# Two-layer transformer trunk: three attention branches, gated mixing, squared-ReLU MLP

A Trainium2 kernel in Tile, and a series of changes to it. Each change is traced through the code, then its result is given.

Each of two layers runs `mixer` and then `mlp` on 256 tokens held as two 128-row tiles `xs`. `mixer` projects the transposed activations, runs differential attention, plain attention and latent attention with rotary parts, mixes the three outputs through sigmoid gates, and adds the normalised projection back to `xs`; `mlp` does the same with a squared ReLU. Weights arrive on the sync queue through `raws`, and `split` turns them into high and low float32r halves in `whi` and `wlo`, so `mm3` forms each product with three accumulating matmuls. Activations rotate through the `slab`, `gates`, `work` and `small` pools, and PSUM results through `pacc`, `pmm` and `ptr`. Tracked reads and writes order the engines, and a tile waits at its first write until its tag has a free slot.

## The inputs

The reference program's inputs, by name, type and shape:

~~~text
x: float32 [1, 256, 1024]
positions: int32 [1, 256]
rel_bias: float32 [32, 8]
norm_mix_pre: float32 [2, 1024]
norm_mix_post: float32 [2, 1024]
norm_mlp_pre: float32 [2, 1024]
norm_mlp_post: float32 [2, 1024]
w_in: float32 [2, 1024, 6560]
diff_lambda: float32 [2, 4, 64]
diff_subln: float32 [2, 128]
mla_q_norm: float32 [2, 256]
mla_w_uq: float32 [2, 256, 768]
mla_kv_norm: float32 [2, 128]
mla_w_ukv: float32 [2, 128, 1024]
w_branch: float32 [2, 3, 512, 1024]
w_out: float32 [2, 1024, 1024]
w_up: float32 [2, 1024, 4096]
w_down: float32 [2, 4096, 1024]
~~~

## The kernel

This version passes the check below.

~~~python
import math
from contextlib import ExitStack
import concourse.bass as bass
import concourse.tile as tile
from concourse import mybir
from concourse.masks import make_identity
from concourse._compat import with_exitstack
F32 = mybir.dt.float32
BF16 = mybir.dt.bfloat16
F32R = mybir.dt.float32r
I32 = mybir.dt.int32
AF = mybir.ActivationFunctionType
OP = mybir.AluOpType
D = 1024
S = 256
DEPTH = 2
KT = D // 128
EPS = 1e-6
NEG = -1e30
D_FF = 4096
OFF = dict(dq=0, dk=512, dv=1024, mq=1536, mk=2048, mv=2560, c=3072, g=3488)
CW = 416
MAGIC = 12582912.0
PI_PARTS = (3.140625, 0.00096893310546875, -1.2814998626708984e-06, 1.979060471057892e-09,
            5.115907697472721e-12)
SIN_COEF = (1.0, -0.1666666716337204, 0.008333330973982811, -0.00019840845197904855,
            2.7524476990947733e-06, -2.3874981991411914e-08)
BUCKET_START = tuple(range(17)) + (21, 27, 35, 46, 59, 77, 99, 128, 166, 216)
@with_exitstack
def trunk(ctx: ExitStack, tc: tile.TileContext, x, positions, rel_bias, norm_mix_pre, norm_mix_post,
          norm_mlp_pre, norm_mlp_post, w_in, diff_lambda, diff_subln, mla_q_norm, mla_w_uq,
          mla_kv_norm, mla_w_ukv, w_branch, w_out, w_up, w_down, onehot, inv_freq, out):
    nc = tc.nc
    PSUM = bass.MemoryType.PSUM
    consts = ctx.enter_context(tc.tile_pool(name="consts", bufs=1))
    raws = ctx.enter_context(tc.tile_pool(name="raws", bufs=4))
    whi = ctx.enter_context(tc.tile_pool(name="whi", bufs=6))
    wlo = ctx.enter_context(tc.tile_pool(name="wlo", bufs=6))
    slab = ctx.enter_context(tc.tile_pool(name="slab", bufs=20))
    gpool = ctx.enter_context(tc.tile_pool(name="gates", bufs=8))
    work = ctx.enter_context(tc.tile_pool(name="work", bufs=9))
    small = ctx.enter_context(tc.tile_pool(name="small", bufs=4))
    dram = ctx.enter_context(tc.tile_pool(name="dram", bufs=1, space=bass.MemoryType.DRAM))
    p_acc = ctx.enter_context(tc.tile_pool(name="pacc", bufs=4, space=PSUM))
    p_mm = ctx.enter_context(tc.tile_pool(name="pmm", bufs=2, space=PSUM))
    p_tr = ctx.enter_context(tc.tile_pool(name="ptr", bufs=2, space=PSUM))
    def slab_tile(shape, name):
        return slab.tile(shape, F32, tag="slab", name=name)
    def slab_r(name):
        return slab.tile([128, 2, 2, 256], F32R, tag="slab", name=name)
    def work_tile(name, n=512):
        return work.tile([128, n], F32, tag="work", name=name)
    def acc_tile(name):
        return p_acc.tile([128, 512], F32, tag="acc", name=name)
    def mm_tile(name):
        return p_mm.tile([128, 512], F32, tag="mm", name=name)
    def tr_tile(name):
        return p_tr.tile([128, 512], F32, tag="tr", name=name)
    def small_tile(name, n=2, bufs=4):
        return small.tile([128, n], F32, tag=name, name=name, bufs=bufs)
    xs = [consts.tile([128, D], F32, name=f"x{t}") for t in range(2)]
    for t in range(2):
        nc.sync.dma_start(xs[t], x[0, t * 128:(t + 1) * 128, :])
    ident = consts.tile([128, 128], F32, name="ident")
    make_identity(nc, ident[:])
    halves = consts.tile([128, 8], F32, name="halves")
    nc.gpsimd.memset(halves, -0.5)
    n_rows = 16 + 16 + 4 + 2 + 2
    rows = consts.tile([n_rows, 128], F32, name="rows")
    nc.scalar.dma_start(rows[0:16], norm_mix_pre.rearrange("l (k p) -> (l k) p", p=128))
    nc.scalar.dma_start(rows[16:32], norm_mlp_pre.rearrange("l (k p) -> (l k) p", p=128))
    nc.scalar.dma_start(rows[32:36], mla_q_norm.rearrange("l (k p) -> (l k) p", p=128))
    nc.scalar.dma_start(rows[36:38], mla_kv_norm)
    nc.scalar.dma_start(rows[38:40], diff_subln)
    junk = consts.tile([128, 512], BF16, name="junk")
    cols = consts.tile([128, n_rows], F32, name="cols")
    def setup_cols():
        p = tr_tile("pcols")
        nc.tensor.transpose(p[:, :n_rows], rows[:], ident[:n_rows, :n_rows])
        nc.vector.tensor_copy(cols, p[:, :n_rows])
    def rpow(o, v, n):
        nc.gpsimd.tensor_tensor(o, v, halves[:, :n], op=OP.pow)
    def split(dst_hi, dst_lo, src):
        nc.scalar.activation(dst_hi, src, AF.Copy)
        nc.vector.tensor_tensor(dst_lo, src, dst_hi.bitcast(F32), op=OP.subtract)
    def chunk(src, nk, c, name, parts=None):
        n = nk * c
        raw = raws.tile([128, 1024], F32, tag="raw", name=f"raw_{name}")
        rv = raw[:, :n].rearrange("p (k c) -> p k c", k=nk)
        nc.sync.dma_start(rv, src)
        hi = whi.tile([128, 1024], F32R, tag="hi", name=f"hi_{name}")
        lo = wlo.tile([128, 1024], F32R, tag="lo", name=f"lo_{name}")
        if parts is None:
            split(hi[:, :n], lo[:, :n], raw[:, :n])
        else:
            at = 0
            for v in parts(raw):
                m = v.shape[1] * v.shape[2]
                o = [t[:, at:at + m].rearrange("p (a b) -> p a b", a=v.shape[1]) for t in (hi, lo)]
                split(o[0], o[1], v)
                at += m
        return [(hi[:, k * c:(k + 1) * c], lo[:, k * c:(k + 1) * c]) for k in range(nk)]
    def wslice(w2d, k0, nk, c0, c):
        return w2d[k0 * 128:(k0 + nk) * 128, c0:c0 + c].rearrange("(k p) c -> p k c", p=128)
    def load_t(w2d, c0, c, name, kts=KT):
        nk = 1024 // c
        r = []
        for k0 in range(0, kts, nk):
            r += chunk(wslice(w2d, k0, nk, c0, c), nk, c, f"{name}_{k0}")
        return r
    def load_f(w2d, c0, name, kts=KT):
        r = []
        for k0 in range(0, kts, 4):
            r += chunk(wslice(w2d, k0, 4, c0, 256), 4, 256, f"{name}_{k0}")
        return [[(h[:, b * 128:(b + 1) * 128], l[:, b * 128:(b + 1) * 128]) for h, l in r] for b in range(2)]
    def mm3(ps, stat, mov, first, last):
        (sh, sl), (mh, ml) = stat, mov
        nc.tensor.matmul(ps, sh, mh, start=first, stop=False)
        nc.tensor.matmul(ps, sh, ml, start=False, stop=False)
        nc.tensor.matmul(ps, sl, mh, start=False, stop=last)
    def mm_group(ps, stats, movs):
        n = len(stats)
        for i in range(n):
            mm3(ps, stats[i], movs[i], i == 0, i == n - 1)
    def toks(act, t):
        return [(h[:, t * 128:(t + 1) * 128], l[:, t * 128:(t + 1) * 128]) for h, l in act]
    def new_act(name):
        return [slab_r(f"{name}{p}") for p in range(4)]
    def act_views(tiles):
        return [(tiles[k // 2][:, 0, k % 2, :], tiles[k // 2][:, 1, k % 2, :]) for k in range(KT)]
    def transpose_in(tiles, t, wcol):
        for half in range(2):
            p = tr_tile("pin")
            for j in range(4):
                k = half * 4 + j
                nc.tensor.transpose(p[:, j * 128:(j + 1) * 128], xs[t][:, k * 128:(k + 1) * 128], ident[:])
            for j in range(4):
                k = half * 4 + j
                hi = tiles[k // 2][:, 0, k % 2, t * 128:(t + 1) * 128]
                lo = tiles[k // 2][:, 1, k % 2, t * 128:(t + 1) * 128]
                src = p[:, j * 128:(j + 1) * 128]
                nc.scalar.activation(hi, src, AF.Copy, scale=cols[:, wcol + k:wcol + k + 1])
                nc.vector.scalar_tensor_tensor(lo, src, cols[:, wcol + k:wcol + k + 1], hi.bitcast(F32),
                                               op0=OP.mult, op1=OP.subtract)
    def mean_square(t, ms):
        parts = small_tile("msp", 2)
        for h in range(2):
            nc.scalar.activation(junk, xs[t][:, h * 512:(h + 1) * 512], AF.Square, scale=1.0 / 32.0,
                                 accum_out=parts[:, h:h + 1])
        nc.vector.tensor_scalar(ms, parts[:, 0:1], parts[:, 1:2], EPS, op0=OP.add, op1=OP.add)
    def order_after(i, before):
        tc.add_manual_dep(i.ins, before.ins.name,
                          mybir.DependencyInfo(mybir.DependencyClass.NoSync, mybir.DependencyReason.DATA),
                          reason="issue order of one engine")
    def load_post(w, l, before):
        t = slab_tile([128, D], "wpost")
        row = w[l]
        i = nc.scalar.dma_start(t, bass.AP(tensor=row.tensor, offset=row.offset, ap=[[0, 128], [1, D]]))
        order_after(i, before)
        return t
    def post_norm(t, ps2, wpost, eps_col):
        parts = small_tile("pnp", 2)
        yw = slab_tile([128, D], "yw")
        for h in range(2):
            nc.scalar.activation(junk, ps2[h][:], AF.Square, scale=1.0 / 32.0, accum_out=parts[:, h:h + 1])
            nc.vector.tensor_tensor(yw[:, h * 512:(h + 1) * 512], ps2[h][:],
                                    wpost[:, h * 512:(h + 1) * 512], op=OP.mult)
        v = small_tile("pnv", 1)
        nc.vector.tensor_scalar(v, parts[:, 0:1], parts[:, 1:2], EPS if eps_col is None else eps_col,
                                op0=OP.add, op1=OP.add)
        q = small_tile("pnq", 1)
        rpow(q, v, 1)
        for h in range(2):
            s = slice(h * 512, (h + 1) * 512)
            nc.vector.scalar_tensor_tensor(xs[t][:, s], yw[:, s], q[:, 0:1], xs[t][:, s],
                                           op0=OP.mult, op1=OP.add)
    bias = consts.tile([128, 9, 256], F32, name="bias")
    rope_c = consts.tile([128, 2, 32], F32, name="rope_c")
    rope_s = consts.tile([128, 2, 32], F32, name="rope_s")
    lam = consts.tile([128, DEPTH], F32, name="lam")
    subc = consts.tile([128, DEPTH], F32, name="subc")
    def setup_bias():
        oh = work_tile("oh", 256)[:32]
        nc.gpsimd.dma_start(oh, onehot)
        tab = consts.tile([32, 8], F32, name="tab")
        nc.gpsimd.dma_start(tab, rel_bias)
        p = tr_tile("pbias")
        nc.tensor.matmul(p[:8, :256], tab[:], oh[:], start=True, stop=True)
        cb = work_tile("cb", 384)[:9]
        nc.gpsimd.memset(cb[:, 0:127], NEG)
        nc.gpsimd.memset(cb[:, 127:384], 0.0)
        nc.vector.tensor_copy(cb[:8, 127:383], p[:8, :256])
        scr = dram.tile([9, 384], F32, name="scr")
        nc.gpsimd.dma_start(scr, cb)
        a = scr[:]
        nc.gpsimd.dma_start(bias, bass.AP(tensor=a.tensor, offset=a.offset,
                                          ap=[[1, 128], [384, 9], [1, 256]]))
    def setup_rope():
        pi = consts.tile([128, 2], I32, name="posi")
        nc.gpsimd.dma_start(pi, positions.rearrange("o (t p) -> p (o t)", p=128))
        fr = consts.tile([128, 16], F32, name="freq")
        nc.gpsimd.dma_start(fr, bass.AP(tensor=inv_freq.tensor, offset=inv_freq.offset, ap=[[0, 128], [1, 16]]))
        pf = consts.tile([128, 2], F32, name="posf")
        nc.vector.tensor_copy(pf, pi)
        def rt(name):
            return work_tile(name, 64).rearrange("p (t j f) -> p t j f", t=2, j=2)
        ang, k, z, y, d = rt("ang"), rt("rk"), rt("rz"), rt("ry"), rt("rd")
        V = nc.vector
        for t in range(2):
            for j in range(2):
                V.tensor_scalar(ang[:, t, j, :], fr, pf[:, t:t + 1], None, op0=OP.mult)
        V.tensor_scalar(k[:, :, 0, :], ang[:, :, 0, :], 1.0 / math.pi, MAGIC, op0=OP.mult, op1=OP.add)
        V.tensor_scalar(k[:, :, 1, :], ang[:, :, 1, :], 1.0 / math.pi, 0.5, op0=OP.mult, op1=OP.add)
        V.tensor_scalar(k[:, :, 1, :], k[:, :, 1, :], MAGIC, None, op0=OP.add)
        V.tensor_scalar(k, k, MAGIC, None, op0=OP.subtract)
        V.tensor_scalar(d, k, 0.5, MAGIC, op0=OP.mult, op1=OP.add)
        V.tensor_scalar(d, d, MAGIC, 2.0, op0=OP.subtract, op1=OP.mult)
        V.tensor_tensor(d, k, d, op=OP.subtract)
        V.tensor_tensor(d, d, d, op=OP.mult)
        V.tensor_scalar(d, d, -2.0, 1.0, op0=OP.mult, op1=OP.add)
        V.tensor_scalar(k[:, :, 1, :], k[:, :, 1, :], 0.5, None, op0=OP.subtract)
        for c in PI_PARTS:
            V.scalar_tensor_tensor(ang, k, -c, ang, op0=OP.mult, op1=OP.add)
        V.tensor_tensor(z, ang, ang, op=OP.mult)
        V.tensor_scalar(y, z, SIN_COEF[5], SIN_COEF[4], op0=OP.mult, op1=OP.add)
        for c in SIN_COEF[3::-1]:
            V.tensor_tensor(y, y, z, op=OP.mult)
            V.tensor_scalar(y, y, c, None, op0=OP.add)
        V.tensor_tensor(y, y, ang, op=OP.mult)
        V.tensor_tensor(y, y, d, op=OP.mult)
        V.tensor_copy(rope_c[:, :, 0:16], y[:, :, 1, :])
        V.tensor_copy(rope_c[:, :, 16:32], y[:, :, 1, :])
        V.tensor_scalar(rope_s[:, :, 0:16], y[:, :, 0, :], -1.0, None, op0=OP.mult)
        V.tensor_copy(rope_s[:, :, 16:32], y[:, :, 0, :])
    def setup_lam():
        lv = work_tile("lamv")
        nc.gpsimd.dma_start(lv, bass.AP(tensor=diff_lambda.tensor, offset=diff_lambda.offset,
                                        ap=[[0, 128], [1, DEPTH * 256]]))
        v4 = lv.rearrange("p (g two d) -> p g two d", two=2, d=64)
        pr = work_tile("lamp", 256)
        pv = pr.rearrange("p (g d) -> p g d", d=64)
        nc.vector.tensor_tensor(pv, v4[:, :, 0, :], v4[:, :, 1, :], op=OP.mult)
        dots = consts.tile([128, 2 * DEPTH], F32, name="dots")
        nc.vector.tensor_reduce(dots, pv, axis=mybir.AxisListType.X, op=OP.add)
        nc.scalar.activation(dots, dots, AF.Exp)
        for l in range(DEPTH):
            li = 0.8 - 0.6 * math.exp(-0.3 * l)
            nc.vector.tensor_scalar(lam[:, l:l + 1], dots[:, 2 * l:2 * l + 1], dots[:, 2 * l + 1:2 * l + 2], li,
                                    op0=OP.subtract, op1=OP.add)
            nc.vector.tensor_scalar(subc[:, l:l + 1], cols[:, 38 + l:39 + l], -(1.0 - li), None, op0=OP.mult)
    last_exp = [None]
    def softmax(ps, brow, tag):
        e = work_tile(f"e{tag}", 384)
        nm = small_tile("nm", 2, 6)
        sm = small_tile("sm", 2, 6)
        for qt, (c0, c1) in enumerate(((0, 128), (128, 384))):
            row = bias[:, brow, 0:c1 - c0]
            back = bass.AP(tensor=row.tensor, offset=row.offset + c1 - c0 - 1, ap=[row.ap[0], [-1, c1 - c0]])
            nc.vector.tensor_tensor_reduce(out=e[:, c0:c1], in0=ps[:, c0:c1], in1=back,
                                           scale=-1.0, scalar=3e38, op0=OP.add, op1=OP.min,
                                           accum_out=nm[:, qt:qt + 1])
            last_exp[0] = nc.scalar.activation(e[:, c0:c1], e[:, c0:c1], AF.Exp, bias=nm[:, qt:qt + 1],
                                               scale=-1.0, accum_out=sm[:, qt:qt + 1])
        return e, sm
    def scores(q, k):
        ps = acc_tile("sc")
        nc.tensor.matmul(ps[:, 0:128], q[:, 0:128], k[:, 0:128], start=True, stop=True)
        nc.tensor.matmul(ps[:, 128:384], q[:, 128:256], k, start=True, stop=True)
        return ps
    def transpose_p(p):
        ps = tr_tile("ppt")
        for j in range(3):
            nc.tensor.transpose(ps[:, j * 128:(j + 1) * 128], p[:, j * 128:(j + 1) * 128], ident[:])
        pt = work_tile("pt", 384)
        nc.scalar.activation(pt, ps[:, :384], AF.Copy)
        return pt
    def normalize_p(e, sm):
        rs = small_tile("rs", 2, 6)
        nc.vector.reciprocal(rs, sm)
        nc.vector.tensor_scalar(e[:, 0:128], e[:, 0:128], rs[:, 0:1], None, op0=OP.mult)
        nc.vector.tensor_scalar(e[:, 128:384], e[:, 128:384], rs[:, 1:2], None, op0=OP.mult)
    def av_f(ps, pt, v0, v1):
        nc.tensor.matmul(ps, v0, pt[:, 0:256], start=True, stop=False)
        nc.tensor.matmul(ps[:, 128:256], v1, pt[:, 256:384], start=False, stop=True)
    tiles = new_act("h")
    w_next = None
    def mixer(l, tiles):
        act = act_views(tiles)
        win = w_in[l]
        ms = small_tile("ms", 2, 2)
        rr = small_tile("rr", 2, 2)
        epst = small_tile("epst", 2, 2)
        rb = consts.tile([128, 256], F32, tag="rb", name="rb", bufs=1)
        wc = []
        for k0 in range(0, KT, 2):
            wc += chunk(wslice(win, k0, 2, OFF['c'], CW), 2, CW, f"c{l}_{k0}")
        pcs = []
        for t in range(2):
            transpose_in(tiles, t, l * KT)
            pc = mm_tile("pc")
            mm_group(pc[:, :CW], toks(act, t), wc)
            pcs.append(pc)
            mean_square(t, ms[:, t:t + 1])
            if l == 0 and t == 0:
                pass
        rpow(rr, ms, 2)
        nc.vector.tensor_scalar(epst, ms, EPS, None, op0=OP.mult)
        cq = slab_r("cq")
        ckv = slab_r("ckv")
        rope = work.tile([128, 2, 9, 32], F32, tag="rope", name="rope", bufs=1)
        cns = []
        for t in range(2):
            pc = pcs[t]
            cs = small_tile("cs", 2)
            nc.scalar.activation(junk[:, 0:256], pc[:, 0:256], AF.Square, scale=1.0 / 16.0, accum_out=cs[:, 0:1])
            nc.scalar.activation(junk[:, 256:384], pc[:, 256:384], AF.Square, scale=128.0 ** -0.5,
                                 accum_out=cs[:, 1:2])
            cv = small_tile("cv", 2)
            nc.vector.tensor_scalar(cv, cs, epst[:, t:t + 1], None, op0=OP.add)
            cr = small_tile("cr", 2)
            rpow(cr, cv, 2)
            cn = work_tile("cn", 384)
            nc.scalar.activation(cn[:, 0:256], pc[:, 0:256], AF.Copy, scale=cr[:, 0:1])
            nc.vector.tensor_scalar(cn[:, 256:384], pc[:, 256:384], cr[:, 1:2], None, op0=OP.mult)
            nc.vector.tensor_scalar(rope[:, t, 8, :], pc[:, 384:416], rr[:, t:t + 1], None, op0=OP.mult)
            cns.append(cn)
        prb = tr_tile("prb")
        for t in range(2):
            nc.tensor.transpose(prb[:, t * 128:(t + 1) * 128], rr[:, t:t + 1].to_broadcast([128, 128]), ident[:])
        nc.vector.tensor_copy(rb, prb[:, :256])
        rb2 = rb[:, None, :].to_broadcast([128, 2, 256])
        def v_proj(off, name):
            w = load_t(win, off, 512, f"{name}{l}")
            v = slab_tile([128, 2, 512], name)
            for t in range(2):
                ps = mm_tile(f"p{name}")
                mm_group(ps[:], toks(act, t), w)
                nc.scalar.activation(v[:, t, :], ps[:], AF.Copy, scale=rr[:, t:t + 1])
            return v
        def qk_proj(off_q, off_k, p, scale, name):
            r = slab_tile([128, 2, 2, 256], f"{name}{p}")
            for j, off in ((0, off_q), (1, off_k)):
                w = load_f(win, off + p * 256, f"{name}{l}{p}{j}")
                ps = mm_tile(f"p{name}")
                for b in range(2):
                    mm_group(ps[:, b * 256:(b + 1) * 256], w[b], act)
                nc.vector.scalar_tensor_tensor(r[:, j], ps.rearrange("p (b s) -> p b s", b=2),
                                               scale if j == 0 else 1.0, rb2, op0=OP.mult, op1=OP.mult)
            return r
        def latents():
            for t in range(2):
                cn = cns[t]
                p = tr_tile("pcn")
                for j in range(3):
                    nc.tensor.transpose(p[:, j * 128:(j + 1) * 128], cn[:, j * 128:(j + 1) * 128], ident[:])
                for j, (dst, b, col) in enumerate(((cq, 0, 32 + 2 * l), (cq, 1, 33 + 2 * l), (ckv, 0, 36 + l))):
                    hi = dst[:, 0, b, t * 128:(t + 1) * 128]
                    lo = dst[:, 1, b, t * 128:(t + 1) * 128]
                    src = p[:, j * 128:(j + 1) * 128]
                    nc.scalar.activation(hi, src, AF.Copy, scale=cols[:, col:col + 1])
                    nc.vector.scalar_tensor_tensor(lo, src, cols[:, col:col + 1], hi.bitcast(F32),
                                                   op0=OP.mult, op1=OP.subtract)
        dv = v_proj(OFF['dv'], "dv")
        dqk = [qk_proj(OFF['dq'], OFF['dk'], p, 0.125, "dqk") for p in range(2)]
        if l == 0:
            setup_bias()
            setup_lam()
            setup_rope()
        latents()
        o_a = []
        for p in range(2):
            ot = slab_r(f"oa{p}")
            o_a.append(ot)
            for hh in range(2):
                h = 2 * p + hh
                es = []
                for c in range(2):
                    ps = scores(dqk[p][c * 64:(c + 1) * 64, 0, hh, :], dqk[p][c * 64:(c + 1) * 64, 1, hh, :])
                    es.append(softmax(ps, h, c))
                (e1, s1), (e2, s2) = es
                ratio = small_tile("ratio", 2)
                nc.vector.reciprocal(ratio, s2)
                nc.vector.scalar_tensor_tensor(ratio, ratio, lam[:, l:l + 1], s1, op0=OP.mult, op1=OP.mult)
                se = small_tile("se", 2)
                nc.gpsimd.tensor_tensor(se, s1, s1, op=OP.mult)
                nc.gpsimd.tensor_scalar(se, se, EPS, None, op0=OP.mult)
                for qt, sl in ((0, slice(0, 128)), (1, slice(128, 384))):
                    nc.vector.scalar_tensor_tensor(e1[:, sl], e2[:, sl], ratio[:, qt:qt + 1], e1[:, sl],
                                                   op0=OP.mult, op1=OP.subtract)
                pt = transpose_p(e1)
                po = tr_tile("pod")
                vs = slice(h * 128, (h + 1) * 128)
                nc.tensor.matmul(po[:, 0:128], pt[:, 0:128], dv[:, 0, vs], start=True, stop=True)
                nc.tensor.matmul(po[:, 128:256], pt[:, 128:256], dv[:, 0, vs], start=True, stop=False)
                nc.tensor.matmul(po[:, 128:256], pt[:, 256:384], dv[:, 1, vs], start=False, stop=True)
                os_ = work_tile("os", 256)
                ss = small_tile("ss", 2)
                for qt in range(2):
                    nc.scalar.activation(os_[:, qt * 128:(qt + 1) * 128], po[:, qt * 128:(qt + 1) * 128], AF.Square,
                                         scale=128.0 ** -0.5, accum_out=ss[:, qt:qt + 1])
                nc.gpsimd.tensor_tensor(ss, ss, se, op=OP.add)
                sr = small_tile("sr", 2)
                rpow(sr, ss, 2)
                for qt in range(2):
                    nc.vector.tensor_scalar(os_[:, qt * 128:(qt + 1) * 128], po[:, qt * 128:(qt + 1) * 128],
                                            sr[:, qt:qt + 1], None, op0=OP.mult)
                pt2 = tr_tile("pot")
                for qt in range(2):
                    nc.tensor.transpose(pt2[:, qt * 128:(qt + 1) * 128], os_[:, qt * 128:(qt + 1) * 128], ident[:])
                hi, lo = ot[:, 0, hh, :], ot[:, 1, hh, :]
                nc.scalar.activation(hi, pt2[:, :256], AF.Copy, scale=subc[:, l:l + 1])
                nc.vector.scalar_tensor_tensor(lo, pt2[:, :256], subc[:, l:l + 1], hi.bitcast(F32),
                                               op0=OP.mult, op1=OP.subtract)
        mv = v_proj(OFF['mv'], "mv")
        mqk = [qk_proj(OFF['mq'], OFF['mk'], p, 128.0 ** -0.5, "mqk") for p in range(2)]
        o_b = []
        for p in range(2):
            ot = slab_r(f"ob{p}")
            o_b.append(ot)
            po = acc_tile("pob")
            for hh in range(2):
                h = 2 * p + hh
                e, sm = softmax(scores(mqk[p][:, 0, hh, :], mqk[p][:, 1, hh, :]), 4 + h, 0)
                normalize_p(e, sm)
                pt = transpose_p(e)
                vs = slice(h * 128, (h + 1) * 128)
                av_f(po[:, hh * 256:(hh + 1) * 256], pt, mv[:, 0, vs], mv[:, 1, vs])
            split_out(ot, po)
        uq = []
        for k in range(2):
            uq += chunk(mla_w_uq[l][k * 128:(k + 1) * 128, :].rearrange("p (o c) -> p o c", o=1), 1, 768, f"uq{l}{k}",
                        lambda raw: [raw[:, :768].rearrange("p (h c) -> p h c", c=96)[:, :, 0:64],
                                     raw[:, :768].rearrange("p (h c) -> p h c", c=96)[:, :, 64:96]])
        (ukv,) = chunk(mla_w_ukv[l].rearrange("p (o c) -> p o c", o=1), 1, 1024, f"ukv{l}",
                       lambda raw: [raw.rearrange("p (h c) -> p h c", c=128)[:, :, 0:64],
                                    raw.rearrange("p (h c) -> p h c", c=128)[:, :, 64:128]])
        acq = [(cq[:, 0, j, :], cq[:, 1, j, :]) for j in range(2)]
        akv = [(ckv[:, 0, 0, :], ckv[:, 1, 0, :])]
        sc = 96.0 ** -0.5
        lqk = {}
        def sub(pairs, c0, c):
            return [(h[:, c0:c0 + c], lo[:, c0:c0 + c]) for h, lo in pairs]
        prq = mm_tile("prq")
        for t in range(2):
            mm_group(prq[:, t * 256:(t + 1) * 256], toks(acq, t), sub(uq, 512, 256))
        nc.scalar.activation(rope[:, :, 0:8, :], prq.rearrange("p (t h c) -> p t h c", t=2, c=32), AF.Copy)
        rot = work.tile([128, 2, 9, 32], F32, tag="rot", name="rot", bufs=1)
        for t in range(2):
            ca = rope_c[:, t, None, :].to_broadcast([128, 9, 32])
            s0 = rope_s[:, t, None, 0:16].to_broadcast([128, 9, 16])
            s1 = rope_s[:, t, None, 16:32].to_broadcast([128, 9, 16])
            nc.gpsimd.tensor_tensor(rot[:, t, :, 0:16], rope[:, t, :, 16:32], s0, op=OP.mult)
            nc.gpsimd.tensor_tensor(rot[:, t, :, 16:32], rope[:, t, :, 0:16], s1, op=OP.mult)
            nc.gpsimd.tensor_tensor(rope[:, t], rope[:, t], ca, op=OP.mult)
            nc.gpsimd.tensor_tensor(rot[:, t], rot[:, t], rope[:, t], op=OP.add)
        vl = slab_tile([128, 2, 512], "vl")
        for t in range(2):
            pv = mm_tile("pvl")
            mm_group(pv[:], toks(akv, t), sub([ukv], 512, 512))
            nc.scalar.activation(vl[:, t, :], pv[:], AF.Copy)
        prt = tr_tile("prt")
        for t in range(2):
            for g in range(2):
                nc.tensor.transpose(prt[:, g * 256 + t * 128:g * 256 + (t + 1) * 128],
                                    rot[:, t, 4 * g:4 * g + 4, :].rearrange("p h c -> p (h c)"), ident[:])
        prk = tr_tile("prk")
        for t in range(2):
            nc.tensor.transpose(prk[:32, t * 128:(t + 1) * 128], rot[:, t, 8, :], ident[:])
        qr = work_tile("qr")
        nc.scalar.activation(qr, prt[:], AF.Copy, scale=sc)
        kr = work_tile("kr", 256)
        nc.vector.tensor_copy(kr[:32], prk[:32, 0:256])
        o_c = []
        for p in range(2):
            g = p
            for par in range(2):
                lqk[g, par] = slab_tile([128, 2, 2, 256], f"lqk{g}{par}")
            pq = mm_tile("pqn")
            for j in range(2):
                mm_group(pq[:, j * 256:(j + 1) * 256], sub(uq, (2 * g + j) * 128, 128), acq)
            pk = mm_tile("pkn")
            for j in range(2):
                mm_group(pk[:, j * 256:(j + 1) * 256], sub([ukv], (2 * g + j) * 128, 128), akv)
            for par in range(2):
                qv = pq[par * 64:(par + 1) * 64].rearrange("p (j s) -> p j s", j=2)
                kv = pk[par * 64:(par + 1) * 64].rearrange("p (j s) -> p j s", j=2)
                nc.scalar.activation(lqk[g, par][0:64, 0], qv, AF.Copy, scale=sc)
                nc.vector.tensor_copy(lqk[g, par][0:64, 1], kv)
            for i in range(4):
                nc.vector.tensor_copy(lqk[g, i % 2][64:96, 0, i // 2, :],
                                      qr[32 * i:32 * i + 32, g * 256:(g + 1) * 256])
            for par in range(2):
                nc.vector.tensor_copy(lqk[g, par][64:96, 1], kr[:32, None, 0:256].to_broadcast([32, 2, 256]))
            ot = slab_r(f"oc{p}")
            o_c.append(ot)
            po = acc_tile("poc")
            for hh in range(2):
                pts = []
                for par in range(2):
                    h = 4 * p + 2 * hh + par
                    qk = lqk[p, par]
                    e, sm = softmax(scores(qk[0:96, 0, hh, :], qk[0:96, 1, hh, :]), 8, par)
                    normalize_p(e, sm)
                    pts.append((h, transpose_p(e)))
                for par in range(2):
                    h, pt = pts[par]
                    vs = slice(h * 64, (h + 1) * 64)
                    av_f(po[par * 64:(par + 1) * 64, hh * 256:(hh + 1) * 256], pt, vl[:, 0, vs], vl[:, 1, vs])
            split_out(ot, po)
        sig_after = last_exp[0]
        branches = [[(o[j // 2][:, 0, j % 2, :], o[j // 2][:, 1, j % 2, :]) for j in range(4)] for o in (o_a, o_b, o_c)]
        mixed = new_act("mixed")
        for d in range(4):
            gs = []
            for b in range(3):
                w = load_f(win, OFF['g'] + b * D + d * 256, f"g{l}{b}{d}")
                pg = mm_tile("pg")
                for j in range(2):
                    mm_group(pg[:, j * 256:(j + 1) * 256], w[j], act)
                gt = gpool.tile([128, 2, 256], F32, tag="g", name="g")
                nc.vector.tensor_tensor(gt, pg.rearrange("p (b s) -> p b s", b=2), rb2, op=OP.mult)
                gs.append(gt)
            m = None
            for b in range(3):
                i = nc.scalar.activation(gs[b][:], gs[b][:], AF.Sigmoid)
                order_after(i, sig_after)
                w = load_f(w_branch[l, b], d * 256, f"br{l}{b}{d}", kts=4)
                pb = acc_tile("pb")
                for j in range(2):
                    mm_group(pb[:, j * 256:(j + 1) * 256], w[j], branches[b])
                r = work_tile("br")
                nc.vector.tensor_tensor(r, pb[:], gs[b].rearrange("p b s -> p (b s)"), op=OP.mult)
                if m is None:
                    m = r
                else:
                    nc.gpsimd.tensor_tensor(m, m, r, op=OP.add)
            mv_ = m.rearrange("p (b s) -> p b s", b=2)
            nc.scalar.activation(mixed[d][:, 0], mv_, AF.Copy)
            nc.vector.tensor_tensor(mixed[d][:, 1], mv_, mixed[d][:, 0].bitcast(F32), op=OP.subtract)
        wpost = load_post(norm_mix_post, l, sig_after)
        mact = act_views(mixed)
        out_proj(w_out[l], mact, KT, f"wo{l}", wpost, [None, None])
    def split_out(ot, po):
        v = po.rearrange("p (b s) -> p b s", b=2)
        nc.scalar.activation(ot[:, 0], v, AF.Copy)
        nc.vector.tensor_tensor(ot[:, 1], v, ot[:, 0].bitcast(F32), op=OP.subtract)
    def acc_rows(accs, acts, w, k, t, first, last):
        for h in range(2):
            wh = (w[0][:, h * 512:(h + 1) * 512], w[1][:, h * 512:(h + 1) * 512])
            mm3(accs[t][h][:], toks([acts], t)[0], wh, first, last)
    def out_proj(w2d, act, kts, name, wpost, eps_cols):
        accs = [[acc_tile(f"po{t}{h}") for h in range(2)] for t in range(2)]
        held = []
        for k in range(kts):
            (w,) = chunk(wslice(w2d, k, 1, 0, D), 1, D, f"{name}_{k}")
            if k < kts - 4:
                for t in range(2):
                    acc_rows(accs, act[k], w, k, t, k == 0, False)
            else:
                held.append((k, w))
        for t in range(2):
            for k, w in held:
                acc_rows(accs, act[k], w, k, t, False, k == kts - 1)
            post_norm(t, accs[t], wpost, eps_cols[t])
    def mlp(l, tiles):
        act = act_views(tiles)
        ms = small_tile("ms2", 2, 2)
        ep = small_tile("ep", 2, 2)
        GN = D_FF // 512
        wu = w_up[l]
        us = {}
        relus = []
        def up(g):
            us[g] = [slab_r(f"u{p}") for p in range(2)]
            if g == 0:
                w = load_t(wu, 0, 512, f"up{l}")
                for t in range(2):
                    transpose_in(tiles, t, 16 + l * KT)
                    ps = mm_tile("pu")
                    mm_group(ps[:], toks(act, t), w)
                    r = work_tile("r")
                    relus.append(nc.scalar.activation(r, ps[:], AF.Relu))
                    nc.gpsimd.tensor_tensor(r, r, r, op=OP.mult)
                    pt = tr_tile("put")
                    for j in range(4):
                        nc.tensor.transpose(pt[:, j * 128:(j + 1) * 128], r[:, j * 128:(j + 1) * 128], ident[:])
                    for p in range(2):
                        hi = us[g][p][:, 0, :, t * 128:(t + 1) * 128]
                        lo = us[g][p][:, 1, :, t * 128:(t + 1) * 128]
                        src = pt[:, p * 256:(p + 1) * 256].rearrange("p (b s) -> p b s", b=2)
                        nc.scalar.activation(hi, src, AF.Copy)
                        nc.vector.tensor_tensor(lo, src, hi.bitcast(F32), op=OP.subtract)
                    mean_square(t, ms[:, t:t + 1])
                return
            for p in range(2):
                w = load_f(wu, g * 512 + p * 256, f"up{l}{g}{p}")
                ps = mm_tile("pu")
                for j in range(2):
                    mm_group(ps[:, j * 256:(j + 1) * 256], w[j], act)
                r = work_tile("r")
                nc.scalar.activation(r, ps[:], AF.Relu)
                rv = r.rearrange("p (b s) -> p b s", b=2)
                hi, lo = us[g][p][:, 0], us[g][p][:, 1]
                nc.scalar.activation(hi, rv, AF.Square)
                nc.gpsimd.tensor_tensor(r, r, r, op=OP.mult)
                nc.vector.tensor_tensor(lo, rv, hi.bitcast(F32), op=OP.subtract)
        accs = []
        held = []
        wd = w_down[l]
        def down(g):
            if not accs:
                accs.extend([acc_tile(f"pd{t}{h}") for h in range(2)] for t in range(2))
            for j in range(4):
                k = g * 4 + j
                (w,) = chunk(wslice(wd, k, 1, 0, D), 1, D, f"wd{l}_{k}")
                a = (us[g][j // 2][:, 0, j % 2, :], us[g][j // 2][:, 1, j % 2, :])
                if g < GN - 1:
                    for t in range(2):
                        acc_rows(accs, a, w, k, t, k == 0, False)
                else:
                    held.append((k, w, a))
        up(0)
        nc.vector.tensor_tensor(ep, ms, ms, op=OP.mult)
        nc.vector.tensor_scalar(ep, ep, EPS, None, op0=OP.mult)
        wpost = load_post(norm_mlp_post, l, relus[0])
        for g in range(1, GN):
            up(g)
            down(g - 1)
        down(GN - 1)
        for t in range(2):
            for k, w, a in held:
                acc_rows(accs, a, w, k, t, False, k == D_FF // 128 - 1)
            post_norm(t, accs[t], wpost, ep[:, t:t + 1])
            if l == DEPTH - 1:
                for h in range(2):
                    nc.sync.dma_start(out[0, t * 128:(t + 1) * 128, h * 512:(h + 1) * 512],
                                      xs[t][:, h * 512:(h + 1) * 512])
    setup_cols()
    for l in range(DEPTH):
        if l:
            tiles = new_act("h")
        mixer(l, tiles)
        tiles = new_act("h2")
        mlp(l, tiles)
_INS = ['x', 'positions', 'rel_bias', 'norm_mix_pre', 'norm_mix_post', 'norm_mlp_pre', 'norm_mlp_post',
        'w_in', 'diff_lambda', 'diff_subln', 'mla_q_norm', 'mla_w_uq', 'mla_kv_norm', 'mla_w_ukv',
        'w_branch', 'w_out', 'w_up', 'w_down']
def kernel(**inputs):
    import numpy as _np
    import concourse.bacc as _bacc
    import concourse.tile as _tile
    from concourse import mybir as _mybir
    from concourse.bass_utils import run_bass_kernel_spmd as _run
    onehot = _np.zeros((32, 256), _np.float32)
    for i in range(256):
        onehot[max(b for b, s in enumerate(BUCKET_START) if s <= i), i] = 1.0
    inv_freq = _np.float32(10000.0) ** (-_np.arange(16, dtype=_np.float32) * _np.float32(2.0) / _np.float32(32.0))
    nc = _bacc.Bacc("TRN2", target_bir_lowering=False, num_devices=1)
    arrays, args = {}, []
    for name in _INS + ['onehot', 'inv_freq']:
        a = {'onehot': onehot, 'inv_freq': inv_freq}.get(name)
        if a is None:
            a = _np.ascontiguousarray(inputs[name])
        arrays[f"in_{name}_dram"] = a
        args.append(nc.dram_tensor(f"in_{name}_dram", a.shape, _mybir.dt.from_np(a.dtype), kind="ExternalInput").ap())
    args.append(nc.dram_tensor("out_0_dram", (1, S, D), F32, kind="ExternalOutput").ap())
    with _tile.TileContext(nc, schedule_with_timeline_sim=True) as tc:
        trunk(tc, *args)
    r = _run(nc, [arrays], core_ids=[0])
    return r.results[0]["out_0_dram"]
~~~

## The check

Each version is built for the chip and then run in the instruction-level simulator with its race detector on. The run must end, and the outputs must be finite and agree with the reference within bounds. A version can fail by a data race (a PSUM bank conflict among them), a semaphore race, a deadlock, NaN or inf, wrong values, a read of memory that it has not written, or a refusal by the build. The simulator fills memory that was never written with NaN and refuses most reads of bytes that still belong to an earlier tile. Tile gives a tile its slot at its first write; tiles of one tag take their slots in the order in which the code first writes them, while other ready work may be reordered; a deadlock over slots is found when the kernel is built.

## Change 1, to the kernel above

~~~diff
--- before.py
+++ after.py
@@ -36,9 +36,11 @@
     raws = ctx.enter_context(tc.tile_pool(name="raws", bufs=4))
     whi = ctx.enter_context(tc.tile_pool(name="whi", bufs=6))
     wlo = ctx.enter_context(tc.tile_pool(name="wlo", bufs=6))
-    slab = ctx.enter_context(tc.tile_pool(name="slab", bufs=20))
+    slab = ctx.enter_context(tc.tile_pool(name="slab", bufs=14))
+    souts = ctx.enter_context(tc.tile_pool(name="souts", bufs=6))
     gpool = ctx.enter_context(tc.tile_pool(name="gates", bufs=8))
-    work = ctx.enter_context(tc.tile_pool(name="work", bufs=9))
+    work = ctx.enter_context(tc.tile_pool(name="work", bufs=7))
+    prep = ctx.enter_context(tc.tile_pool(name="prep", bufs=3))
     small = ctx.enter_context(tc.tile_pool(name="small", bufs=4))
     dram = ctx.enter_context(tc.tile_pool(name="dram", bufs=1, space=bass.MemoryType.DRAM))
     p_acc = ctx.enter_context(tc.tile_pool(name="pacc", bufs=4, space=PSUM))
@@ -48,8 +50,12 @@
         return slab.tile(shape, F32, tag="slab", name=name)
     def slab_r(name):
         return slab.tile([128, 2, 2, 256], F32R, tag="slab", name=name)
+    def out_r(name):
+        return souts.tile([128, 2, 2, 256], F32R, tag="souts", name=name)
     def work_tile(name, n=512):
         return work.tile([128, n], F32, tag="work", name=name)
+    def prep_tile(name, n=512):
+        return prep.tile([128, n], F32, tag="prep", name=name)
     def acc_tile(name):
         return p_acc.tile([128, 512], F32, tag="acc", name=name)
     def mm_tile(name):
@@ -319,7 +325,7 @@
             nc.vector.tensor_scalar(cv, cs, epst[:, t:t + 1], None, op0=OP.add)
             cr = small_tile("cr", 2)
             rpow(cr, cv, 2)
-            cn = work_tile("cn", 384)
+            cn = prep_tile("cn", 384)
             nc.scalar.activation(cn[:, 0:256], pc[:, 0:256], AF.Copy, scale=cr[:, 0:1])
             nc.vector.tensor_scalar(cn[:, 256:384], pc[:, 256:384], cr[:, 1:2], None, op0=OP.mult)
             nc.vector.tensor_scalar(rope[:, t, 8, :], pc[:, 384:416], rr[:, t:t + 1], None, op0=OP.mult)
@@ -369,7 +375,7 @@
         latents()
         o_a = []
         for p in range(2):
-            ot = slab_r(f"oa{p}")
+            ot = out_r(f"oa{p}")
             o_a.append(ot)
             for hh in range(2):
                 h = 2 * p + hh
@@ -415,7 +421,7 @@
         mqk = [qk_proj(OFF['mq'], OFF['mk'], p, 128.0 ** -0.5, "mqk") for p in range(2)]
         o_b = []
         for p in range(2):
-            ot = slab_r(f"ob{p}")
+            ot = out_r(f"ob{p}")
             o_b.append(ot)
             po = acc_tile("pob")
             for hh in range(2):
@@ -466,9 +472,9 @@
         prk = tr_tile("prk")
         for t in range(2):
             nc.tensor.transpose(prk[:32, t * 128:(t + 1) * 128], rot[:, t, 8, :], ident[:])
-        qr = work_tile("qr")
+        qr = prep_tile("qr")
         nc.scalar.activation(qr, prt[:], AF.Copy, scale=sc)
-        kr = work_tile("kr", 256)
+        kr = prep_tile("kr", 256)
         nc.vector.tensor_copy(kr[:32], prk[:32, 0:256])
         o_c = []
         for p in range(2):
@@ -491,7 +497,7 @@
                                       qr[32 * i:32 * i + 32, g * 256:(g + 1) * 256])
             for par in range(2):
                 nc.vector.tensor_copy(lqk[g, par][64:96, 1], kr[:32, None, 0:256].to_broadcast([32, 2, 256]))
-            ot = slab_r(f"oc{p}")
+            ot = out_r(f"oc{p}")
             o_c.append(ot)
             po = acc_tile("poc")
             for hh in range(2):
@@ -571,7 +577,7 @@
         us = {}
         relus = []
         def up(g):
-            us[g] = [slab_r(f"u{p}") for p in range(2)]
+            us[g] = [out_r(f"u{p}") for p in range(2)]
             if g == 0:
                 w = load_t(wu, 0, 512, f"up{l}")
                 for t in range(2):
~~~

The change gives the branch outputs and `u` tiles a six-slot `souts` pool and `cn`, `qr` and `kr` a three-slot `prep` pool, cutting `slab` to 14 slots and `work` to 7. Two things are to be checked: whether every `slab` tile, in first-write order, finds one of 14 slots free or freed by work that can run, and whether all pools together fit an SBUF partition.

In code order `slab` is first written by four `h`, `dv`, two `dqk`, then `cq` and `ckv` in `latents()`, `mv`, two `mqk`, `vl`, the `lqk` pairs, four `mixed`, `wpost` and two `yw`. Nine are live at `ckv`: 4 + 1 + 2 + 2. Branch A's reads of `dv` and `dqk` end above `mv`, so `mv` and `mqk` bring the count back to nine, and `vl` with one `lqk` pair does so again after branch B. `mlp` keeps four `h2` and `wpost` before its `yw`. Fourteen slots cover this. `souts` carries six branch tiles, later four `u`; `prep` carries two `cn`, later `qr` and `kr`; `work` peaks at four of the five tiles of `setup_rope`.

Per partition, in KiB: `consts` 20.94, `raws` 16, `whi` and `wlo` 48, `slab` 56, `souts` 24, `gates` 16, `work` 14 plus 4.5 for `rope` and `rot`, `prep` 6, `small` 2.25. The sum is 207.69. The Trainium skill's page "SBUF — State Buffer" leaves 224 − 16 = 208, so the pools fit.

Verdict: it passes the check.

Result: the version passed the check.

## Change 2, to the kernel above

~~~diff
--- before.py
+++ after.py
@@ -143,20 +143,16 @@
                 nc.vector.scalar_tensor_tensor(lo, src, cols[:, wcol + k:wcol + k + 1], hi.bitcast(F32),
                                                op0=OP.mult, op1=OP.subtract)
     def mean_square(t, ms):
+        junk = work_tile("junk", 1024 // 2)
         parts = small_tile("msp", 2)
         for h in range(2):
             nc.scalar.activation(junk, xs[t][:, h * 512:(h + 1) * 512], AF.Square, scale=1.0 / 32.0,
                                  accum_out=parts[:, h:h + 1])
         nc.vector.tensor_scalar(ms, parts[:, 0:1], parts[:, 1:2], EPS, op0=OP.add, op1=OP.add)
-    def order_after(i, before):
-        tc.add_manual_dep(i.ins, before.ins.name,
-                          mybir.DependencyInfo(mybir.DependencyClass.NoSync, mybir.DependencyReason.DATA),
-                          reason="issue order of one engine")
-    def load_post(w, l, before):
-        t = slab_tile([128, D], "wpost")
+    def load_post(w, l):
+        t = consts.tile([128, D], F32, tag="wpost", name="wpost")
         row = w[l]
-        i = nc.scalar.dma_start(t, bass.AP(tensor=row.tensor, offset=row.offset, ap=[[0, 128], [1, D]]))
-        order_after(i, before)
+        nc.sync.dma_start(t, bass.AP(tensor=row.tensor, offset=row.offset, ap=[[0, 128], [1, D]]))
         return t
     def post_norm(t, ps2, wpost, eps_col):
         parts = small_tile("pnp", 2)
@@ -523,7 +519,9 @@
             m = None
             for b in range(3):
                 i = nc.scalar.activation(gs[b][:], gs[b][:], AF.Sigmoid)
-                order_after(i, sig_after)
+                tc.add_manual_dep(i.ins, sig_after.ins.name,
+                                  mybir.DependencyInfo(mybir.DependencyClass.NoSync, mybir.DependencyReason.DATA),
+                                  reason="one activation table at a time")
                 w = load_f(w_branch[l, b], d * 256, f"br{l}{b}{d}", kts=4)
                 pb = acc_tile("pb")
                 for j in range(2):
@@ -537,7 +535,7 @@
             mv_ = m.rearrange("p (b s) -> p b s", b=2)
             nc.scalar.activation(mixed[d][:, 0], mv_, AF.Copy)
             nc.vector.tensor_tensor(mixed[d][:, 1], mv_, mixed[d][:, 0].bitcast(F32), op=OP.subtract)
-        wpost = load_post(norm_mix_post, l, sig_after)
+        wpost = load_post(norm_mix_post, l)
         mact = act_views(mixed)
         out_proj(w_out[l], mact, KT, f"wo{l}", wpost, [None, None])
     def split_out(ot, po):
@@ -569,7 +567,8 @@
         GN = D_FF // 512
         wu = w_up[l]
         us = {}
-        relus = []
+        def square_split(u, r, n):
+            return
         def up(g):
             us[g] = [slab_r(f"u{p}") for p in range(2)]
             if g == 0:
@@ -579,7 +578,7 @@
                     ps = mm_tile("pu")
                     mm_group(ps[:], toks(act, t), w)
                     r = work_tile("r")
-                    relus.append(nc.scalar.activation(r, ps[:], AF.Relu))
+                    nc.scalar.activation(r, ps[:], AF.Relu)
                     nc.gpsimd.tensor_tensor(r, r, r, op=OP.mult)
                     pt = tr_tile("put")
                     for j in range(4):
@@ -622,7 +621,7 @@
         up(0)
         nc.vector.tensor_tensor(ep, ms, ms, op=OP.mult)
         nc.vector.tensor_scalar(ep, ep, EPS, None, op0=OP.mult)
-        wpost = load_post(norm_mlp_post, l, relus[0])
+        wpost = load_post(norm_mlp_post, l)
         for g in range(1, GN):
             up(g)
             down(g - 1)
~~~

The change gives `mean_square` a `junk` tile from `work`, moves `wpost` from `slab` into a single `consts` slot loaded on the sync queue, and removes `order_after`. Two things are to be checked: whether the one `wpost` slot is released by each `post_norm` pair before the next `load_post` writes it, and whether the pools with the added `wpost` buffer fit an SBUF partition.

Each `wpost` is read only by the `tensor_tensor` in `post_norm`, twice per token tile. `mixer` ends with both `post_norm` calls before `mlp` reaches its `load_post`, and `mlp` ends with both of its own before the next layer's `load_post`. Every later load therefore waits for readers that stand earlier in the code, and one slot is enough.

`junk` in `mean_square` uses the tag `work` and adds no slot, and the `junk` in `consts` stays for `post_norm` and `mixer`. `wpost` adds 1024 × 4 bytes to `consts`: `x0` and `x1` 8 KiB, `bias` 9, `junk` 1, `rb` 1, the small tables 1.94, `wpost` 4, in all 24.94. Then come `raws` 16, `whi` 24, `wlo` 24, `slab` still 20 × 4 = 80, `gates` 16, and `work` 18 plus 4.5 for `rope` and `rot`. That is 207.44 KiB.

The pool `small` follows, with 72 slots over its tags at 32 bytes each, 2.25 KiB, for a total of 209.69. The Trainium skill's page "SBUF — State Buffer" gives 224 − 16 = 208 KiB per partition, so `small` cannot be placed.

Verdict: the build refuses it.

Result: the version was refused by the build.

~~~text
ValueError: Not enough space for pool "small" with 2.25 kb per partition, max_allocated=0 in MemoryType.SB. There was 0.40625 kb per partition left
  Pool allocated at kernel.py:42
  line 667, in kernel: trunk(tc, *args)
~~~

## Change 3, to the kernel above

~~~diff
--- before.py
+++ after.py
@@ -148,15 +148,10 @@
             nc.scalar.activation(junk, xs[t][:, h * 512:(h + 1) * 512], AF.Square, scale=1.0 / 32.0,
                                  accum_out=parts[:, h:h + 1])
         nc.vector.tensor_scalar(ms, parts[:, 0:1], parts[:, 1:2], EPS, op0=OP.add, op1=OP.add)
-    def order_after(i, before):
-        tc.add_manual_dep(i.ins, before.ins.name,
-                          mybir.DependencyInfo(mybir.DependencyClass.NoSync, mybir.DependencyReason.DATA),
-                          reason="issue order of one engine")
-    def load_post(w, l, before):
+    def load_post(w, l):
         t = slab_tile([128, D], "wpost")
         row = w[l]
-        i = nc.scalar.dma_start(t, bass.AP(tensor=row.tensor, offset=row.offset, ap=[[0, 128], [1, D]]))
-        order_after(i, before)
+        nc.sync.dma_start(t, bass.AP(tensor=row.tensor, offset=row.offset, ap=[[0, 128], [1, D]]))
         return t
     def post_norm(t, ps2, wpost, eps_col):
         parts = small_tile("pnp", 2)
@@ -523,7 +518,9 @@
             m = None
             for b in range(3):
                 i = nc.scalar.activation(gs[b][:], gs[b][:], AF.Sigmoid)
-                order_after(i, sig_after)
+                tc.add_manual_dep(i.ins, sig_after.ins.name,
+                                  mybir.DependencyInfo(mybir.DependencyClass.NoSync, mybir.DependencyReason.DATA),
+                                  reason="one activation table at a time")
                 w = load_f(w_branch[l, b], d * 256, f"br{l}{b}{d}", kts=4)
                 pb = acc_tile("pb")
                 for j in range(2):
@@ -537,7 +534,7 @@
             mv_ = m.rearrange("p (b s) -> p b s", b=2)
             nc.scalar.activation(mixed[d][:, 0], mv_, AF.Copy)
             nc.vector.tensor_tensor(mixed[d][:, 1], mv_, mixed[d][:, 0].bitcast(F32), op=OP.subtract)
-        wpost = load_post(norm_mix_post, l, sig_after)
+        wpost = load_post(norm_mix_post, l)
         mact = act_views(mixed)
         out_proj(w_out[l], mact, KT, f"wo{l}", wpost, [None, None])
     def split_out(ot, po):
@@ -569,7 +566,8 @@
         GN = D_FF // 512
         wu = w_up[l]
         us = {}
-        relus = []
+        def square_split(u, r, n):
+            return
         def up(g):
             us[g] = [slab_r(f"u{p}") for p in range(2)]
             if g == 0:
@@ -579,7 +577,7 @@
                     ps = mm_tile("pu")
                     mm_group(ps[:], toks(act, t), w)
                     r = work_tile("r")
-                    relus.append(nc.scalar.activation(r, ps[:], AF.Relu))
+                    nc.scalar.activation(r, ps[:], AF.Relu)
                     nc.gpsimd.tensor_tensor(r, r, r, op=OP.mult)
                     pt = tr_tile("put")
                     for j in range(4):
@@ -622,7 +620,7 @@
         up(0)
         nc.vector.tensor_tensor(ep, ms, ms, op=OP.mult)
         nc.vector.tensor_scalar(ep, ep, EPS, None, op0=OP.mult)
-        wpost = load_post(norm_mlp_post, l, relus[0])
+        wpost = load_post(norm_mlp_post, l)
         for g in range(1, GN):
             up(g)
             down(g - 1)
~~~

The change loads `wpost` from the sync queue instead of the scalar queue, drops `order_after` and `relus`, and writes the sigmoid's manual dependency inline. Two things are to be checked: whether the `wpost` load can take its `slab` slot without holding back sync-queue weight loads needed to free that slot, and whether each sigmoid still carries its dependency on `sig_after` with no removed name left in use.

`wpost` in `mixer` is first written after `mixed[3]` in `slab` order, and `mixed[3]` is computed from the last gates and branch products, so all their weight loads precede the new sync load. Counting four `h`, six branch tiles, four `mixed` and `wpost` gives 15 of 20 slots. All earlier `dv`, `dqk`, `mv`, `mqk`, `cq`, `ckv`, `vl` and `lqk` readers stand above and use weights loaded above. In `mlp`, `wpost` follows `us[0]`, whose first writes need all four chunks of `up(0)`; four `h2`, two `u` and `wpost` make 7. The load never needs a slot that a later sync load must free, and `post_norm` waits for its data.

`sig_after = last_exp[0]` is still set before the gate loop, and the inline `tc.add_manual_dep(i.ins, sig_after.ins.name,` passes the two instructions and the dependency that `order_after` passed, with another `reason` text, for each of the 12 sigmoids of a layer. Both `load_post` calls drop the third argument, the sigmoid no longer calls `order_after`, and both uses of `relus` are gone. `square_split` is never called. No removed name is left in use.

Verdict: it passes the check.

Result: the version passed the check.

## Change 4, on top of change 3

~~~diff
--- before.py
+++ after.py
@@ -482,10 +482,10 @@
                 nc.scalar.activation(lqk[g, par][0:64, 0], qv, AF.Copy, scale=sc)
                 nc.vector.tensor_copy(lqk[g, par][0:64, 1], kv)
             for i in range(4):
-                nc.vector.tensor_copy(lqk[g, i % 2][64:96, 0, i // 2, :],
-                                      qr[32 * i:32 * i + 32, g * 256:(g + 1) * 256])
+                nc.scalar.activation(lqk[g, i % 2][64:96, 0, i // 2, :],
+                                     prt[32 * i:32 * i + 32, g * 256:(g + 1) * 256], AF.Copy, scale=sc)
             for par in range(2):
-                nc.vector.tensor_copy(lqk[g, par][64:96, 1], kr[:32, None, 0:256].to_broadcast([32, 2, 256]))
+                nc.vector.tensor_copy(lqk[g, par][64:96, 1], prk[:32, None, 0:256].to_broadcast([32, 2, 256]))
             ot = slab_r(f"oc{p}")
             o_c.append(ot)
             po = acc_tile("poc")
~~~

The change fills partitions 64 to 95 of each `lqk` tile directly from `prt` and `prk` in PSUM, rather than from the SBUF copies `qr` and `kr`. Two things are to be checked: whether the two `ptr` slots can serve `transpose_p` for the first group while the second group still has to read `prt` and `prk`, and whether each `lqk` slice receives its own head with scale `sc` applied once.

`ptr` has `bufs=2`, and `prt` and `prk` take both slots before `for p in range(2)`. `qr` and `kr` are still written, but the fills of `lqk` rows 64 to 95 now read `prt` and `prk` in pass 0 and again in pass 1. Between them, pass 0 calls `transpose_p`, whose `ps = tr_tile("ppt")` needs a third slot.

The pass 1 fills write `lqk[1, 0]` and `lqk[1, 1]`. In `slab` order these follow `oc0`, which `split_out` first writes after pass 0's `av_f` calls, and each `av_f` reads the `pt` made by `transpose_p`. So `ppt` waits for `prt` and `prk`, their release waits for the `lqk[1, par]` fills, these wait for `oc0`, and `oc0` waits for `ppt`. Pass 1's `pqn` and `pkn` can be computed meanwhile, but they then hold both `pmm` slots.

The values are right: rows `32 * i` of `prt` hold head 4g + i, slice `[g, i % 2]`, `i // 2` serves head 4p + 2hh + par, and `sc` enters once. That does not help, since the slots are locked.

Verdict: it deadlocks.

Result: the version deadlocked.

~~~text
DeadlockException: Deadlock detected!
Tile ppt_1458 (needed by I-1459, InstMatmult from kernel.py::268) is waiting for a slot of tag 'tr' of pool 'ptr' (bufs=2); all of that tag's slots are held by prk_1403, prt_1398.
Tile pg_1674 (needed by I-1675, InstMatmult from kernel.py::118) is waiting for a slot of tag 'mm' of pool 'pmm' (bufs=2); all of that tag's slots are held by pkn_1549, pqn_1536.
Tile hi_br000_0_1854 (needed by I-1856, InstActivation from kernel.py::84) is waiting for a slot of tag 'hi' of pool 'whi' (bufs=6); all of that tag's slots are held by hi_g000_0_1664, hi_g000_4_1670, hi_g010_0_1727, hi_g010_4_1733, hi_g020_0_1790, hi_g020_4_1796.
[cut]
~~~

## Change 5, on top of change 3

~~~diff
--- before.py
+++ after.py
@@ -6,7 +6,6 @@
 from concourse.masks import make_identity
 from concourse._compat import with_exitstack
 F32 = mybir.dt.float32
-BF16 = mybir.dt.bfloat16
 F32R = mybir.dt.float32r
 I32 = mybir.dt.int32
 AF = mybir.ActivationFunctionType
@@ -34,9 +33,9 @@
     PSUM = bass.MemoryType.PSUM
     consts = ctx.enter_context(tc.tile_pool(name="consts", bufs=1))
     raws = ctx.enter_context(tc.tile_pool(name="raws", bufs=4))
-    whi = ctx.enter_context(tc.tile_pool(name="whi", bufs=6))
-    wlo = ctx.enter_context(tc.tile_pool(name="wlo", bufs=6))
-    slab = ctx.enter_context(tc.tile_pool(name="slab", bufs=20))
+    whi = ctx.enter_context(tc.tile_pool(name="whi", bufs=7))
+    wlo = ctx.enter_context(tc.tile_pool(name="wlo", bufs=7))
+    slab = ctx.enter_context(tc.tile_pool(name="slab", bufs=17))
     gpool = ctx.enter_context(tc.tile_pool(name="gates", bufs=8))
     work = ctx.enter_context(tc.tile_pool(name="work", bufs=9))
     small = ctx.enter_context(tc.tile_pool(name="small", bufs=4))
@@ -61,18 +60,17 @@
     xs = [consts.tile([128, D], F32, name=f"x{t}") for t in range(2)]
     for t in range(2):
         nc.sync.dma_start(xs[t], x[0, t * 128:(t + 1) * 128, :])
+    n_rows = 16 + 16 + 4 + 2 + 2
+    rows = consts.tile([n_rows, 128], F32, name="rows")
+    nc.gpsimd.dma_start(rows[0:16], norm_mix_pre.rearrange("l (k p) -> (l k) p", p=128))
+    nc.gpsimd.dma_start(rows[16:32], norm_mlp_pre.rearrange("l (k p) -> (l k) p", p=128))
+    nc.gpsimd.dma_start(rows[32:36], mla_q_norm.rearrange("l (k p) -> (l k) p", p=128))
+    nc.gpsimd.dma_start(rows[36:38], mla_kv_norm)
+    nc.gpsimd.dma_start(rows[38:40], diff_subln)
     ident = consts.tile([128, 128], F32, name="ident")
     make_identity(nc, ident[:])
     halves = consts.tile([128, 8], F32, name="halves")
     nc.gpsimd.memset(halves, -0.5)
-    n_rows = 16 + 16 + 4 + 2 + 2
-    rows = consts.tile([n_rows, 128], F32, name="rows")
-    nc.scalar.dma_start(rows[0:16], norm_mix_pre.rearrange("l (k p) -> (l k) p", p=128))
-    nc.scalar.dma_start(rows[16:32], norm_mlp_pre.rearrange("l (k p) -> (l k) p", p=128))
-    nc.scalar.dma_start(rows[32:36], mla_q_norm.rearrange("l (k p) -> (l k) p", p=128))
-    nc.scalar.dma_start(rows[36:38], mla_kv_norm)
-    nc.scalar.dma_start(rows[38:40], diff_subln)
-    junk = consts.tile([128, 512], BF16, name="junk")
     cols = consts.tile([128, n_rows], F32, name="cols")
     def setup_cols():
         p = tr_tile("pcols")
@@ -143,13 +141,14 @@
                 nc.vector.scalar_tensor_tensor(lo, src, cols[:, wcol + k:wcol + k + 1], hi.bitcast(F32),
                                                op0=OP.mult, op1=OP.subtract)
     def mean_square(t, ms):
+        junk = work_tile("junk", 1024 // 2)
         parts = small_tile("msp", 2)
         for h in range(2):
             nc.scalar.activation(junk, xs[t][:, h * 512:(h + 1) * 512], AF.Square, scale=1.0 / 32.0,
                                  accum_out=parts[:, h:h + 1])
         nc.vector.tensor_scalar(ms, parts[:, 0:1], parts[:, 1:2], EPS, op0=OP.add, op1=OP.add)
     def load_post(w, l):
-        t = slab_tile([128, D], "wpost")
+        t = consts.tile([128, D], F32, tag="wpost", name="wpost")
         row = w[l]
         nc.sync.dma_start(t, bass.AP(tensor=row.tensor, offset=row.offset, ap=[[0, 128], [1, D]]))
         return t
@@ -157,6 +156,7 @@
         parts = small_tile("pnp", 2)
         yw = slab_tile([128, D], "yw")
         for h in range(2):
+            junk = work_tile("junk")
             nc.scalar.activation(junk, ps2[h][:], AF.Square, scale=1.0 / 32.0, accum_out=parts[:, h:h + 1])
             nc.vector.tensor_tensor(yw[:, h * 512:(h + 1) * 512], ps2[h][:],
                                     wpost[:, h * 512:(h + 1) * 512], op=OP.mult)
@@ -198,7 +198,7 @@
         pf = consts.tile([128, 2], F32, name="posf")
         nc.vector.tensor_copy(pf, pi)
         def rt(name):
-            return work_tile(name, 64).rearrange("p (t j f) -> p t j f", t=2, j=2)
+            return consts.tile([128, 2, 2, 16], F32, name=name)
         ang, k, z, y, d = rt("ang"), rt("rk"), rt("rz"), rt("ry"), rt("rd")
         V = nc.vector
         for t in range(2):
@@ -306,6 +306,7 @@
         cns = []
         for t in range(2):
             pc = pcs[t]
+            junk = work_tile("junkc", 384)
             cs = small_tile("cs", 2)
             nc.scalar.activation(junk[:, 0:256], pc[:, 0:256], AF.Square, scale=1.0 / 16.0, accum_out=cs[:, 0:1])
             nc.scalar.activation(junk[:, 256:384], pc[:, 256:384], AF.Square, scale=128.0 ** -0.5,
@@ -432,7 +433,7 @@
         acq = [(cq[:, 0, j, :], cq[:, 1, j, :]) for j in range(2)]
         akv = [(ckv[:, 0, 0, :], ckv[:, 1, 0, :])]
         sc = 96.0 ** -0.5
-        lqk = {}
+        lqk = {(g, par): slab_tile([128, 2, 2, 256], f"lqk{g}{par}") for g in range(2) for par in range(2)}
         def sub(pairs, c0, c):
             return [(h[:, c0:c0 + c], lo[:, c0:c0 + c]) for h, lo in pairs]
         prq = mm_tile("prq")
@@ -662,7 +663,7 @@
         arrays[f"in_{name}_dram"] = a
         args.append(nc.dram_tensor(f"in_{name}_dram", a.shape, _mybir.dt.from_np(a.dtype), kind="ExternalInput").ap())
     args.append(nc.dram_tensor("out_0_dram", (1, S, D), F32, kind="ExternalOutput").ap())
-    with _tile.TileContext(nc, schedule_with_timeline_sim=True) as tc:
+    with _tile.TileContext(nc) as tc:
         trunk(tc, *args)
     r = _run(nc, [arrays], core_ids=[0])
     return r.results[0]["out_0_dram"]
~~~

The change resizes `whi`, `wlo` and `slab`, moves `rows` loads to gpsimd, `wpost` and rope scratch to `consts` and `junk` to `work`, creates all `lqk` tiles together, and drops the timeline-simulation scheduling option. Two things are to be checked: whether 17 `slab` slots suffice in first-write order with `lqk` created early, and whether the single `wpost` slot is free before each later `load_post`.

The comprehension for `lqk` makes four tiles, but `lqk[g, par] = slab_tile([128, 2, 2, 256], f"lqk{g}{par}")` in the loop replaces each before any write, and an unwritten tile takes no slot. First-write order is unchanged. The fullest points are four `h`, `cq`, `ckv`, two `oa`, two `ob`, `vl` and two `lqk`, 13, and four `h`, six branch tiles and three `mixed`, 13. Both are under 17.

`wpost` is loaded twice per layer. Both `post_norm` calls that read one load come before the next `load_post` in the code, and their weight chunks come earlier still, so the single slot is released without needing the waiting load.

In space, `consts` loses 1 KiB for `junk` and gains 4 for `wpost` and 1.25 for five separately named rope tiles, reaching 25.19. With `raws` 16, `whi` and `wlo` 56, `slab` 68, `gates` 16, `work` 22.5 and `small` 2.25, the sum is 205.94 KiB; the Trainium skill's page "SBUF — State Buffer" leaves 208. Every use of `junk` now has a local `work` tile that no line reads, so its own writes are all that its slot waits for. The scheduling option leaves tracked dependencies in force.

Verdict: it passes the check.

Result: the version passed the check.
